# A change to a kernel

A Trainium2 kernel in Tile. Each change is traced through the code before it is run; then its result is given, and at the end why.

## The inputs

From the reference program:

~~~python
D_MODEL = 1024
BATCH = 1
SEQ = 256
DEPTH = 2
HEAD_DIM = 64
N_MOBA_HEADS = D_MODEL // (2 * HEAD_DIM)
N_DSA_HEADS = D_MODEL // (2 * HEAD_DIM)
MOBA_WIDTH = N_MOBA_HEADS * HEAD_DIM
DSA_WIDTH = N_DSA_HEADS * HEAD_DIM
MIX_WIDTH = MOBA_WIDTH + DSA_WIDTH
ROPE_THETA = 500000.0
ROPE_DIM = HEAD_DIM // 4
MOBA_BLOCK = 256
MOBA_TOPK = 3
MOBA_Q_CHUNK = 32
N_IDX_HEADS = 8
IDX_DIM = 64
DSA_TOPK = 256
DSA_Q_CHUNK = 64
D_FF = 2816
CONV_WIDTH = 3
NORM_EPS = 1e-6
N_MOD = 6
PROJ_WIDTH = 3 * MOBA_WIDTH + 3 * DSA_WIDTH + N_IDX_HEADS * IDX_DIM + IDX_DIM + N_IDX_HEADS
kernel_name = "moba_dsa_hymba_hybrid_block"
_drawn_inputs = setup_inputs
def setup_inputs(seed: int = 0) -> dict:
    key = jax.random.key(seed)
    ks = jax.random.split(key, 20)
    f32 = jnp.float32
    nrm = lambda k, shape, s: jax.random.normal(k, shape, f32) * s
    return {
        "x": nrm(ks[0], (BATCH, SEQ, D_MODEL), 1.0),
        "c": nrm(ks[1], (BATCH, D_MODEL), 1.0),
        "w_ada": nrm(ks[2], (DEPTH, D_MODEL, N_MOD * D_MODEL), 0.5 * D_MODEL ** -0.5),
        "b_ada": nrm(ks[3], (DEPTH, N_MOD * D_MODEL), 0.02),
        "g_pre_mix": 1.0 + nrm(ks[4], (DEPTH, D_MODEL), 0.02),
        "w_in": nrm(ks[5], (DEPTH, D_MODEL, PROJ_WIDTH), D_MODEL ** -0.5),
        "g_moba_out": 1.0 + nrm(ks[6], (DEPTH, MOBA_WIDTH), 0.1),
        "g_dsa_out": 1.0 + nrm(ks[7], (DEPTH, DSA_WIDTH), 0.1),
        "w_out": nrm(ks[8], (DEPTH, MIX_WIDTH, D_MODEL), MIX_WIDTH ** -0.5),
        "g_post_mix": 1.0 + nrm(ks[9], (DEPTH, D_MODEL), 0.02),
        "g_pre_ffn": 1.0 + nrm(ks[10], (DEPTH, D_MODEL), 0.02),
        "w_up_act": nrm(ks[11], (DEPTH, D_MODEL, D_FF), D_MODEL ** -0.5),
        "w_up_lin": nrm(ks[12], (DEPTH, D_MODEL, D_FF), D_MODEL ** -0.5),
        "w_conv": nrm(ks[13], (DEPTH, CONV_WIDTH, D_FF), CONV_WIDTH ** -0.5),
        "b_conv": nrm(ks[14], (DEPTH, D_FF), 0.02),
        "w_down": nrm(ks[15], (DEPTH, D_FF, D_MODEL), D_FF ** -0.5),
        "g_post_ffn": 1.0 + nrm(ks[16], (DEPTH, D_MODEL), 0.02),
    }
def setup_inputs(seed=0):
    import zlib
    import numpy as np
    out = dict(_drawn_inputs(seed))
    spreads = {}
    factors = {'g_post_mix': 5.087, 'g_pre_ffn': 4.181, 'b_conv': 5.425, 'g_post_ffn': 15.418}
    for name, (base, spread) in spreads.items():
        noise = np.random.default_rng([zlib.crc32(name.encode()), seed]).standard_normal(out[name].shape)
        drawn = base * np.exp(spread * noise) if base else spread * noise
        out[name] = __import__('jax').numpy.asarray(drawn.astype(out[name].dtype))
    for name, factor in factors.items():
        out[name] = (out[name] * factor).astype(out[name].dtype)
    return out
~~~

## The kernel

This version passes the check below.

~~~python
from contextlib import ExitStack
import numpy as np
import concourse.bass as bass
import concourse.tile as tile
from concourse import mybir
from concourse._compat import with_exitstack
from concourse.masks import make_identity
F32 = mybir.dt.float32
F32R = mybir.dt.float32r
BF = mybir.dt.bfloat16
AF = mybir.ActivationFunctionType
OP = mybir.AluOpType
AX = mybir.AxisListType
D = 1024
S = 256
DEPTH = 2
HD = 64
FF = 2816
NF = FF // 128
EPS = 1e-6
TOPK = 64
NEG = -1.0e30
FILL = -1.0e38
MARK = -3.0e38
_QI, _KI = 3072, 3584
CHUNKS = [
    ("ia", list(range(_QI, _QI + 256)) + list(range(_KI, _KI + 36))),
    ("ib", list(range(_QI + 256, _QI + 512)) + list(range(_KI + 36, _KI + 72))),
] + [(n, list(range(512 * i, 512 * i + 512))) for i, n in enumerate(("mq", "mk", "mv", "dq", "dk", "dv"))]
CCOLS = dict(CHUNKS)
STREAM = DEPTH * (6 * D * D + D * 3656 + D * D + 3 * D * FF)
class Background:
    def __init__(self):
        self.chains = {}
    def add(self, chain, gen):
        self.chains.setdefault(chain, []).append([gen, 0])
    def tick(self):
        for c in list(self.chains.values()):
            if c:
                c[0][1] -= 1
                self._advance(c)
    def _advance(self, c):
        while c and c[0][1] <= 0:
            try:
                c[0][1] = next(c[0][0]) or 1
            except StopIteration:
                c.pop(0)
    def run(self, main):
        for _ in main:
            self.tick()
    def drain(self, *names):
        while any(self.chains.get(n) for n in names):
            self.tick()
@with_exitstack
def trunk(ctx: ExitStack, tc, plan, x, c, stream, small, rope, out):
    nc = tc.nc
    pool = lambda name, **k: ctx.enter_context(tc.tile_pool(name=name, **k))
    con = pool("con", bufs=1)
    wrk = pool("wrk", bufs=2)
    wts = pool("wts", bufs=4)
    ps = pool("ps", bufs=1, space=bass.MemoryType.PSUM)
    bg = Background()
    def bank(i):
        return ps.tile([128, 512], F32, name=f"b{i}", tag=f"b{i}")
    tps = {"free": [6, 7], "n": 0}
    def tp_bank():
        tps["n"] += 1
        return bank(tps["free"][tps["n"] % len(tps["free"])])
    def t2(dt=F32):
        return wrk.tile([128, 512], dt, name="t2", tag="t2", bufs=11)
    def big(name, dt=F32):
        return wrk.tile([128, 4, S], dt, name=name, tag="big", bufs=7)
    def tiny(n):
        return wrk.tile([128, n], F32, name=f"tiny{n}", tag=f"tiny{n}", bufs=8)
    st = {"off": 0, "behind": ()}
    def load(*units):
        n = sum(u[3] for u in units)
        t = wts.tile([128, 2048], F32, name="raw", tag="raw", bufs=6)
        nc.sync.dma_start(t[:, :n], bass.AP(tensor=stream.tensor, offset=stream.offset + st["off"],
                                            ap=[[n, 128], [1, n]]))
        st["off"] += 128 * n
        plan.append(units)
        r, o = [], 0
        for u in units:
            r.append(t[:, o:o + u[3]])
            o += u[3]
        return r
    def split(raw, where=None):
        n = raw.shape[-1]
        if where is None:
            hi = wts.tile([128, 1024], F32R, name="wh", tag="wh", bufs=5)
            lo = wts.tile([128, 1024], F32R, name="wl", tag="wl", bufs=5)
        else:
            hi = big("dh", F32R).rearrange("p a b -> p (a b)")
            lo = big("dl", F32R).rearrange("p a b -> p (a b)")
        with ExitStack() as behind:
            for ins in st["behind"]:
                behind.enter_context(tc.issue_after(ins))
            nc.scalar.activation(out=hi[:, :n], in_=raw, func=AF.Copy)
            nc.vector.tensor_tensor(out=lo[:, :n], in0=raw, in1=hi[:, :n].bitcast(F32), op=OP.subtract)
        return hi, lo
    xt = con.tile([128, 2, D], F32, name="xt")
    ct = con.tile([128, 8], F32, name="ct")
    smt = con.tile([128, DEPTH, 176], F32, name="smt")
    rt = con.tile([128, 2, 4, 16], F32, name="rt")
    nc.scalar.dma_start(ct, c.rearrange("b (p k) -> p (b k)", p=128))
    ident = con.tile([128, 128], F32, name="ident")
    make_identity(nc, ident)
    cs = con.tile([128, 8], F32, name="cs")
    nc.scalar.activation(out=cs, in_=ct, func=AF.Silu)
    cs32 = con.tile([128, 8, 32], F32, name="cs32")
    nc.vector.tensor_copy(cs32, cs[:, :, None].to_broadcast([128, 8, 32]))
    negi = con.tile([128, 128], BF, name="negi")
    nc.vector.tensor_scalar(out=negi, in0=ident, scalar1=NEG, scalar2=None, op0=OP.mult)
    late = con.tile([128, 256], F32, name="late")
    nc.gpsimd.memset(late, 0.0)
    nc.gpsimd.affine_select(out=late[:, 128:], in_=late[:, 128:], pattern=[[-1, 128]],
                            compare_op=OP.is_ge, fill=1.0, base=0, channel_multiplier=1)
    lateb = con.tile([128, 128], BF, name="lateb")
    nc.vector.tensor_copy(lateb, late[:, 128:])
    fill = con.tile([128, 256], F32, name="fill")
    nc.vector.tensor_scalar(out=fill, in0=late, scalar1=FILL, scalar2=None, op0=OP.mult)
    mhalf = con.tile([128, 1], F32, name="mhalf")
    nc.gpsimd.memset(mhalf, -0.5)
    mods = [con.tile([128, 48], F32, name=f"mod{l}") for l in range(DEPTH)]
    def scol(l, name):
        o = {"b_ada": 0, "g_pre_mix": 48, "g_pre_ffn": 56, "g_post_mix": 64, "g_post_ffn": 72,
             "g_moba": 80, "g_dsa": 84, "w0": 88, "w1": 110, "w2": 132, "bc": 154}[name]
        return smt[:, l, o:]
    def gemv(l, chunks, b, gap, first=0):
        nch = len(chunks)
        nk = 4 // nch
        p = bank(b)
        for i in range(8 // nk):
            r = load(("a", l, (chunks, i * nk, nk), 2048))[0]
            for k in range(nk):
                kt = i * nk + k
                for j in range(nch):
                    g = k * nch + j
                    nc.tensor.matmul(p[32 * g:32 * g + 32, :], lhsT=cs32[:, kt, :],
                                     rhs=r[:, 512 * g:512 * g + 512], start=i == 0, stop=i == 8 // nk - 1)
            if i >= first:
                yield gap
        e = t2()
        nc.scalar.activation(out=e, in_=p, func=AF.Copy)
        yield 2
        q = bank(b)
        for j in range(4):
            nc.tensor.transpose(q[:, 128 * j:128 * j + 128], e[:, 128 * j:128 * j + 128], ident)
        qv = q.rearrange("p (a g r) -> p g a r", a=4, g=4)[:, :, :, 0]
        m = mods[l][:, 4 * chunks[0]:4 * (chunks[-1] + 1)].rearrange("p (g a) -> p g a", a=4)
        bv = scol(l, "b_ada")[:, 4 * chunks[0]:4 * (chunks[-1] + 1)].rearrange("p (g a) -> p g a", a=4)
        nc.vector.tensor_tensor(out=m, in0=qv[:, :nch], in1=bv, op=OP.add)
        for k in range(1, nk):
            nc.vector.tensor_tensor(out=m, in0=qv[:, k * nch:(k + 1) * nch], in1=m, op=OP.add)
    def gemv_v(l, j0, j1, gap):
        for j in range(j0, j1, 2):
            r = load(("v_a", l, j, 2048))[0]
            for i in range(2):
                ri = r[:, 1024 * i:1024 * i + 1024]
                nc.vector.scalar_tensor_tensor(out=ri, in0=ri, scalar=1.0, in1=crow, op0=OP.mult, op1=OP.mult,
                                               accum_out=mods[l][:, j + i:j + i + 1])
                yield gap
        nc.vector.tensor_tensor(out=mods[l][:, j0:j1], in0=mods[l][:, j0:j1],
                                in1=scol(l, "b_ada")[:, j0:j1], op=OP.add)
    def pre_scale(l, which):
        a = wrk.tile([128, 8], F32, name="prescale", tag="prescale", bufs=2)
        o = 8 if which == "mix" else 32
        nc.vector.scalar_tensor_tensor(out=a, in0=mods[l][:, o:o + 8], scalar=1.0,
                                       in1=scol(l, "g_pre_" + which)[:, :8], op0=OP.add, op1=OP.mult)
        return a, mods[l][:, o - 8:o]
    def gate_rows(l, which):
        o = 16 if which == "mix" else 40
        gc = wrk.tile([128, 8], F32, name="gatecol", tag="gatecol", bufs=2)
        nc.vector.tensor_tensor(out=gc, in0=mods[l][:, o:o + 8],
                                in1=scol(l, "g_post_" + which)[:, :8], op=OP.mult)
        g = wrk.tile([128, D], F32, name="gate", tag="gate", bufs=1)
        spread(g, gc)
        return g
    def spread(rows, cols):
        for b in range(2):
            p = tp_bank()
            for j in range(4):
                k = 4 * b + j
                nc.tensor.transpose(p[:, 128 * j:128 * j + 128],
                                    cols[:, k:k + 1].to_broadcast([128, 128]), ident)
            nc.scalar.activation(out=rows[:, 512 * b:512 * b + 512], in_=p, func=AF.Copy)
    def rstd(parts, n):
        s = tiny(2)
        for i, a in enumerate(parts):
            junk = t2(BF)
            nc.scalar.activation(out=junk, in_=a, func=AF.Square, scale=float(n) ** -0.5,
                                 accum_out=s[:, i:i + 1])
        r = tiny(1)
        if len(parts) == 1:
            nc.gpsimd.tensor_scalar(out=r, in0=s[:, 0:1], scalar1=EPS, scalar2=None, op0=OP.add)
        else:
            nc.gpsimd.tensor_scalar(out=r, in0=s[:, 0:1], scalar1=s[:, 1:2], scalar2=EPS, op0=OP.add, op1=OP.add)
        r2 = tiny(1)
        nc.gpsimd.tensor_tensor(out=r2, in0=r, in1=mhalf, op=OP.pow)
        return r2
    def hT_tiles():
        return (wrk.tile([128, 8, S], F32R, name="hh", tag="hh", bufs=2),
                wrk.tile([128, 8, S], F32R, name="hl", tag="hl", bufs=2))
    def turn4(x, b):
        p = bank(b)
        for j in range(4):
            nc.tensor.transpose(p[:, 128 * j:128 * j + 128], x[:, 128 * j:128 * j + 128], ident)
        return p
    def to_T(p, t, k0, scale, bias, hh, hl, on_act=False):
        f = t2()
        for j in range(4):
            pj, fj = p[:, 128 * j:128 * j + 128], f[:, 128 * j:128 * j + 128]
            if on_act:
                a = nc.scalar.activation(out=fj, in_=pj, func=AF.Identity, scale=scale[:, j:j + 1],
                                     bias=bias[:, j:j + 1])
            elif bias is None:
                nc.vector.tensor_scalar(out=fj, in0=pj, scalar1=scale[:, j:j + 1], scalar2=None, op0=OP.mult)
            else:
                nc.vector.tensor_scalar(out=fj, in0=pj, scalar1=scale[:, j:j + 1],
                                        scalar2=bias[:, j:j + 1], op0=OP.mult, op1=OP.add)
        ks = slice(k0, k0 + 4)
        tt = slice(128 * t, 128 * t + 128)
        fv = f.rearrange("p (k t) -> p k t", k=4)
        if on_act:
            nc.vector.tensor_copy(hh[:, ks, tt], fv)
        else:
            a = nc.scalar.activation(out=hh[:, ks, tt], in_=fv, func=AF.Copy)
        d = nc.vector.tensor_tensor(out=hl[:, ks, tt], in0=fv, in1=hh[:, ks, tt].bitcast(F32), op=OP.subtract)
        return a.ins, d.ins
    def stat(t):
        return rstd([xt[:, t, :512], xt[:, t, 512:]], D)
    def norm_T(t, r, banks):
        xn = [t2(), t2()]
        for h in range(2):
            nc.vector.tensor_scalar(out=xn[h], in0=xt[:, t, 512 * h:512 * h + 512], scalar1=r, scalar2=None,
                                    op0=OP.mult)
        return [turn4(xn[h], banks[h]) for h in range(2)]
    def mod_T(p, t, scale, bias, hh, hl):
        i = [to_T(p[h], t, 4 * h, scale[:, 4 * h:], bias[:, 4 * h:], hh, hl, on_act=h == 1) for h in (1, 0)]
        return i[1][0], i[1][1]
    def residual(t, y, g):
        r = rstd(y, D)
        d = [t2(), t2()]
        for h in range(2):
            nc.vector.tensor_tensor(out=d[h], in0=y[h], in1=g[:, 512 * h:512 * h + 512], op=OP.mult)
        yield
        for h in range(2):
            xh = xt[:, t, 512 * h:512 * h + 512]
            nc.vector.scalar_tensor_tensor(out=xh, in0=d[h], scalar=r, in1=xh, op0=OP.mult, op1=OP.add)
        yield
    def boundary(ys, g, scale, bias, hh, hl, filler):
        r0, r1 = residual(0, ys[0], g), residual(1, ys[1], g)
        next(r0)
        next(r0)
        next(r1)
        s0 = stat(0)
        next(r1)
        p0 = norm_T(0, s0, (4, 5))
        filler()
        s1 = stat(1)
        mod_T(p0, 0, scale, bias, hh, hl)
        p1 = norm_T(1, s1, (6, 4))
        return mod_T(p1, 1, scale, bias, hh, hl)
    def rope_out(p, dst, t, is_q, nh):
        i = 0 if is_q else 2
        nc.scalar.activation(out=dst[:, :, 16:], in_=p[:, :, 16:], func=AF.Copy, scale=0.125 if is_q else 1.0)
        a = wrk.tile([128, 8, 16], F32, name="ra", tag="ra", bufs=2)[:, :nh]
        b = wrk.tile([128, 8, 16], F32, name="rb", tag="rb", bufs=2)[:, :nh]
        cosv = rt[:, t, i, :][:, None, :].to_broadcast([128, nh, 16])
        sinv = rt[:, t, i + 1, :][:, None, :].to_broadcast([128, nh, 16])
        nc.vector.tensor_tensor(out=a, in0=p[:, :, :16], in1=cosv, op=OP.mult)
        nc.vector.tensor_tensor(out=b[:, :, :8], in0=p[:, :, 8:16], in1=sinv[:, :, :8], op=OP.mult)
        nc.vector.tensor_tensor(out=b[:, :, 8:], in0=p[:, :, :8], in1=sinv[:, :, 8:], op=OP.mult)
        nc.vector.tensor_tensor(out=dst[:, :, :16], in0=a, in1=b, op=OP.add)
    def heads_T(src, dst, t):
        yield 4
        p = tp_bank()
        for j in range(4):
            nc.tensor.transpose(p[:, 128 * j:128 * j + 128], src[:, 128 * j:128 * j + 128], ident)
        nc.vector.tensor_copy(dst[:, :, 128 * t:128 * t + 128], p.rearrange("p (j t) -> p j t", j=4))
    acc = {"n": 0}
    def project_units(l, name):
        n = len(CCOLS[name])
        per = 2 if n == 512 else 3
        u = [("w", l, (name, k, min(per, 8 - k)), min(per, 8 - k) * n) for k in range(0, 8, per)]
        return [u[i:i + 2] for i in range(0, len(u), 2)]
    def project(l, name, hh, hl, nbanks, done):
        n = len(CCOLS[name])
        w = []
        for us in project_units(l, name):
            for u, raw in zip(us, first.pop(0) if first else load(*us)):
                hi, lo = split(raw)
                w += [(hi[:, j * n:j * n + n], lo[:, j * n:j * n + n]) for j in range(u[2][2])]
        for t in range(2):
            tt = slice(128 * t, 128 * t + 128)
            a = bank(acc["n"] % nbanks)
            acc["n"] += 1
            for k in range(8):
                for i, (l_, r_) in enumerate(((hh, 0), (hl, 0), (hh, 1))):
                    nc.tensor.matmul(a[:, :n], lhsT=l_[:, k, tt], rhs=w[k][r_],
                                     start=k == 0 and i == 0, stop=k == 7 and i == 2)
                yield
            done(t, a[:, :n])
    def indexer(t, qiT, kiT, wi, res):
        nk = 128 * (t + 1)
        nh = 512 // nk
        sc = wrk.tile([128, 256], F32, name="iscore", tag="iscore", bufs=2)[:, :nk]
        first = True
        for b in range(4 // nh):
            pp = [bank(4), bank(5)]
            for j in range(nh):
                for par in range(2):
                    o = 64 * par
                    nc.tensor.matmul(pp[par][:, j * nk:j * nk + nk],
                                     lhsT=qiT[o:o + 64, b * nh + j, 128 * t:128 * t + 128],
                                     rhs=kiT[o:o + 64, :nk], start=True, stop=True)
            for par in range(2):
                r = t2()
                nc.scalar.activation(out=r, in_=pp[par], func=AF.Relu)
                for j in range(nh):
                    h = 2 * (b * nh + j) + par
                    nc.vector.scalar_tensor_tensor(out=sc, in0=r[:, j * nk:j * nk + nk], scalar=wi[:, h:h + 1],
                                                   in1=fill[:, 256 - nk:] if first else sc,
                                                   op0=OP.mult, op1=OP.add)
                    first = False
            yield 3
        m8 = tiny(8)
        for _ in range(TOPK // 8):
            nc.vector.max(out=m8, in_=sc)
            nc.vector.match_replace(out=sc, in_to_replace=m8, in_values=sc, imm_value=MARK)
            yield 1
        mask = wrk.tile([128, 256], BF, name="mask", tag="mask", bufs=2)[:, :nk]
        nc.vector.scalar_tensor_tensor(out=mask, in0=sc, scalar=-2.0e38, in1=late[:, 256 - nk:],
                                       op0=OP.is_gt, op1=OP.max)
        res[t] = mask
    def attend(qT, kT, v, masks, finish):
        sets = [(0, 0), (1, 0), (1, 1)]
        outs = {}
        live = {}
        def scores(i):
            t, b = sets[i]
            nk = 128 * (t + 1)
            nh = 512 // nk
            mask = masks[t] if masks is not None else None
            pp = [bank(4 + par).rearrange("p (h k) -> p h k", h=nh) for par in range(2)]
            for pv in pp:
                if mask is None:
                    nc.tensor.matmul(pv[:, :, nk - 128:], lhsT=negi,
                                     rhs=lateb[:, None, :].to_broadcast([128, nh, 128]),
                                     start=True, stop=False, skip_group_check=True)
                else:
                    nc.tensor.matmul(pv, lhsT=negi, rhs=mask[:, None, :].to_broadcast([128, nh, nk]),
                                     start=True, stop=False, skip_group_check=True)
            for j in range(nh):
                for par in range(2):
                    q = 64 * par
                    nc.tensor.matmul(pp[par][:, j, :], lhsT=qT[q:q + 64, b * nh + j, 128 * t:128 * t + 128],
                                     rhs=kT[q:q + 64, b * nh + j, :nk], start=False, stop=True,
                                     skip_group_check=True)
            for par in range(2):
                pv = pp[par]
                nm = tiny(4)[:, :nh]
                nc.vector.tensor_reduce(out=nm, in_=pv, axis=AX.X, op=OP.max, negate=True)
                e = t2()
                ev = e.rearrange("p (h k) -> p h k", h=nh)
                sm = tiny(4)[:, :nh]
                for j in range(nh):
                    nc.scalar.activation(out=ev[:, j, :], in_=pv[:, j, :], func=AF.Exp, bias=nm[:, j:j + 1],
                                         accum_out=sm[:, j:j + 1])
                rs = wrk.tile([128, 4], F32, name="rs", tag="rs", bufs=4)[:, :nh]
                nc.vector.reciprocal(out=rs, in_=sm)
                live[i, par] = [e, rs]
        def turn(i, par):
            e = live[i, par][0]
            tp = tp_bank()
            for j in range(4):
                nc.tensor.transpose(tp[:, 128 * j:128 * j + 128], e[:, 128 * j:128 * j + 128], ident)
            eT = t2()
            nc.scalar.activation(out=eT, in_=tp, func=AF.Copy)
            live[i, par][0] = eT
        def values(i, par):
            t, b = sets[i]
            nb = t + 1
            nh = 4 // nb
            eT, rs = live.pop((i, par))
            if t not in outs:
                outs[t] = wrk.tile([128, 512], F32, name="o", tag="o", bufs=3)
            o = outs[t].rearrange("p (j r d) -> p j r d", r=2, d=HD)[:, b * nh:b * nh + nh, par, :]
            po = tp_bank()
            for j in range(nh):
                h = 2 * (b * nh + j) + par
                for k in range(nb):
                    nc.tensor.matmul(po[:, 64 * j:64 * j + 64],
                                     lhsT=eT[:, 128 * (j * nb + k):128 * (j * nb + k) + 128],
                                     rhs=v[:, 2 * k:2 * k + 2, :].rearrange("p a b -> p (a b)")[:, 64 * h:64 * h + 64],
                                     start=k == 0, stop=k == nb - 1)
            nc.vector.tensor_tensor(out=o, in0=po[:, :64 * nh].rearrange("p (h d) -> p h d", d=HD),
                                    in1=rs[:, :, None].to_broadcast([128, nh, HD]), op=OP.mult)
        for i in range(len(sets)):
            scores(i)
            if i:
                values(i - 1, 0)
                values(i - 1, 1)
                if sets[i - 1][0] != sets[i][0]:
                    bg.add("out", finish(sets[i - 1][0], outs[sets[i - 1][0]]))
            yield 4
            turn(i, 0)
            yield 1
            turn(i, 1)
            yield 1
        values(len(sets) - 1, 0)
        values(len(sets) - 1, 1)
        bg.add("out", finish(1, outs[1]))
    def group_out(t, o, g, k0, hh, hl):
        r = rstd([o], 512)
        on = t2()
        nc.vector.tensor_scalar(out=on, in0=o, scalar1=r, scalar2=None, op0=OP.mult)
        yield 4
        tps["n"] += 1
        to_T(turn4(on, tps["free"][tps["n"] % len(tps["free"])]), t, k0, g, None, hh, hl)
    def mm3(y, hh, hl, wh, wl, first, last):
        nc.tensor.matmul(y, lhsT=hh, rhs=wh, start=first, stop=False)
        nc.tensor.matmul(y, lhsT=hl, rhs=wh, start=False, stop=False)
        nc.tensor.matmul(y, lhsT=hh, rhs=wl, start=False, stop=last)
    def ffn_load(l, i, raws):
        raws.extend(load(("u", l, i, 1024), ("v", l, i, 1024)))
        raws.extend(load(("d", l, i, 1024), ("u", l, i + 1, 1024)))
        raws.extend(load(("v", l, i + 1, 1024), ("d", l, i + 1, 1024)))
    def half(a, h):
        return a[:, 512 * h:512 * h + 512]
    nc.scalar.dma_start(smt, small)
    crow = con.tile([128, D], F32, name="crow")
    tps["free"] = [6]
    spread(crow, cs)
    tps["free"] = [6, 7]
    turned = None
    for i, _ in enumerate(gemv(0, (0, 1, 2, 3), 7, 1)):
        if i == 3:
            nc.sync.dma_start(xt[:, 0, :], x[0, :128, :])
            turned = norm_T(0, stat(0), (4, 5))
        if i == 7:
            first = [load(*u) for u in project_units(0, "ia")]
            nc.sync.dma_start(xt[:, 1, :], x[0, 128:, :])
            nc.sync.dma_start(rt, rope)
    hh, hl = hT_tiles()
    scale, bias = pre_scale(0, "mix")
    mod_T(turned, 0, scale, bias, hh, hl)
    mod_T(norm_T(1, stat(1), (6, 7)), 1, scale, bias, hh, hl)
    for l in range(DEPTH):
        qiT = big("qT")
        kiT = wrk.tile([128, S], F32, name="kiT", tag="kiT", bufs=1)
        qs, kis, wis = {}, {}, {}
        def idx_out(b, t, a):
            if b == 0:
                qs[t] = t2()
                kis[t] = wrk.tile([128, 128], F32, name="ki", tag="ki", bufs=2)
                wis[t] = wrk.tile([128, 8], F32, name="wi", tag="wi", bufs=2)
            q, ki = qs[t], kis[t]
            rope_out(a[:, :256].rearrange("p (h d) -> p h d", d=HD),
                     q[:, 256 * b:256 * b + 256].rearrange("p (h d) -> p h d", d=HD), t, True, 4)
            if b == 0:
                rope_out(a[:, None, 256:292], ki[:, None, :36], t, False, 1)
                return
            nc.scalar.activation(out=ki[:, 36:64], in_=a[:, 256:284], func=AF.Copy)
            nc.scalar.activation(out=wis[t], in_=a[:, 284:292], func=AF.Copy, scale=8.0 ** -0.5)
            nc.vector.tensor_copy(ki[:, 64:], ki[:, :64])
            bg.add("T", heads_T(q, qiT, t))
            bg.add("T", ki_T(ki, t))
        def ki_T(ki, t):
            p = tp_bank()
            nc.tensor.transpose(p[:, :128], ki, ident)
            nc.vector.tensor_copy(kiT[:, 128 * t:128 * t + 128], p[:, :128])
            yield 1
        def qk_done(dst, is_q):
            def f(t, a):
                r = t2()
                rope_out(a.rearrange("p (h d) -> p h d", d=HD), r.rearrange("p (h d) -> p h d", d=HD), t, is_q, 8)
                bg.add("T", heads_T(r, dst, t))
            return f
        def v_done(dst):
            def f(t, a):
                nc.scalar.activation(out=dst[:, 2 * t:2 * t + 2, :], in_=a.rearrange("p (a b) -> p a b", a=2),
                                     func=AF.Copy)
            return f
        def run_project(name, done):
            bg.run(project(l, name, hh, hl, 3, done))
        oh, ol = hT_tiles()
        run_project("ia", lambda t, a: idx_out(0, t, a))
        run_project("ib", lambda t, a: idx_out(1, t, a))
        if l == 0:
            bg.add("ada", gemv_v(l, 16, 32, 4))
        bg.add("ada", gemv(l, (8, 9), 3, 10))
        masks = {}
        mqT, mkT, mv = big("qT"), big("kT"), big("v")
        run_project("mq", qk_done(mqT, True))
        bg.drain("T")
        for t in range(2):
            bg.add("att", indexer(t, qiT, kiT, wis[t], masks))
        run_project("mk", qk_done(mkT, False))
        run_project("mv", v_done(mv))
        bg.drain("T")
        bg.add("att", attend(mqT, mkT, mv, None, lambda t, o: group_out(t, o, scol(l, "g_moba"), 0, oh, ol)))
        dqT, dkT, dv = big("qT"), big("kT"), big("v")
        run_project("dq", qk_done(dqT, True))
        run_project("dk", qk_done(dkT, False))
        run_project("dv", v_done(dv))
        bg.drain("T", "ada", "att", "out")
        gate = gate_rows(l, "mix")
        bg.add("att", attend(dqT, dkT, dv, masks, lambda t, o: group_out(t, o, scol(l, "g_dsa"), 4, oh, ol)))
        ys = [[bank(0), bank(1)], [bank(2), bank(3)]]
        wo = {}
        def out_rows(tiles, k0, k1, half_major):
            for k in range(k0, k1):
                if k not in wo:
                    for kk, raw in zip((k, k + 1), load(("o", l, k, 1024), ("o", l, k + 1, 1024))):
                        wo[kk] = split(raw)
                for t in tiles if half_major is False else ():
                    tt = slice(128 * t, 128 * t + 128)
                    for h in range(2):
                        mm3(ys[t][h], oh[:, k, tt], ol[:, k, tt], half(wo[k][0], h), half(wo[k][1], h),
                            k == 0, k == 7)
                        yield
            for t in tiles if half_major else ():
                tt = slice(128 * t, 128 * t + 128)
                for h in range(2):
                    for k in range(k0, k1):
                        mm3(ys[t][h], oh[:, k, tt], ol[:, k, tt], half(wo[k][0], h), half(wo[k][1], h),
                            k == 0, k == 7)
                        yield
        bg.run(out_rows((0, 1), 0, 4, False))
        bg.drain("att", "out")
        bg.run(out_rows((0, 1), 4, 6, None))
        raws = []
        ffn_load(l, 0, raws)
        ffn0 = [split(raws.pop(0), "ffn0") for _ in range(3)]
        bg.run(out_rows((0, 1), 4, 8, True))
        filler = gemv(l, (10, 11), 7, 30, first=3)
        tps["free"] = [6]
        hh, hl = hT_tiles()
        scale, bias = pre_scale(l, "ffn")
        def fill_in():
            bg.add("ada", filler)
            bg.tick()
        st["behind"] = boundary(ys, gate, scale, bias, hh, hl, fill_in)
        w0, w1, w2, bc = (scol(l, n) for n in ("w0", "w1", "w2", "bc"))
        ys = [[bank(0), bank(1)], [bank(2), bank(3)]]
        pend = []
        def up(i, res):
            p = bank(4 + (i + 1) % 2)
            if i % 2 == 0 and i:
                ffn_load(l, i, raws)
            if i > 2:
                st["behind"] = ()
            for s in range(2):
                hi, lo = split(raws.pop(0)) if i else ffn0[s]
                for k in range(8):
                    kk = slice(128 * k, 128 * k + 128)
                    mm3(p[:, 256 * s:256 * s + 256], hi[:, kk], lo[:, kk], hh[:, k, :], hl[:, k, :],
                        k == 0, k == 7)
                    if k % 2:
                        yield
            dh, dl = split(raws.pop(0), "d") if i else ffn0[2]
            ff = t2()
            z, av = ff[:, :S], ff[:, S:]
            ahl = t2(F32R)
            ah, al = ahl[:, :S], ahl[:, S:]
            nc.scalar.activation(out=z, in_=p[:, :256], func=AF.Identity, scale=w2[:, i:i + 1], bias=bc[:, i:i + 1])
            nc.vector.scalar_tensor_tensor(out=z[:, 1:], in0=p[:, :255], scalar=w1[:, i:i + 1], in1=z[:, 1:],
                                           op0=OP.mult, op1=OP.add)
            nc.vector.scalar_tensor_tensor(out=z[:, 2:], in0=p[:, :254], scalar=w0[:, i:i + 1], in1=z[:, 2:],
                                           op0=OP.mult, op1=OP.add)
            nc.scalar.activation(out=z, in_=z, func=AF.Gelu_apprx_tanh)
            nc.vector.tensor_tensor(out=av, in0=p[:, 256:], in1=z, op=OP.mult)
            nc.scalar.activation(out=ah, in_=av, func=AF.Copy)
            nc.vector.tensor_tensor(out=al, in0=av, in1=ah.bitcast(F32), op=OP.subtract)
            pend.append((i, ah, al, dh, dl))
        def down(items, tiles):
            for t in tiles:
                tt = slice(128 * t, 128 * t + 128)
                for h in range(2):
                    for i, ah, al, dh, dl in items:
                        mm3(ys[t][h], ah[:, tt], al[:, tt], half(dh, h), half(dl, h), i == 0, i == NF - 1)
                        yield
        for i in range(NF):
            if i == 4 and l + 1 < DEPTH:
                bg.add("ada", gemv_v(l + 1, 0, 32, 6))
            bg.run(up(i, None))
            if i < NF - 2 and len(pend) > 1:
                bg.run(down([pend.pop(0)], (0, 1)))
        bg.drain("ada")
        gate = gate_rows(l, "ffn")
        bg.run(down(pend, (0, 1)))
        tps["free"] = [6, 7]
        if l + 1 < DEPTH:
            hh, hl = hT_tiles()
            scale, bias = pre_scale(l + 1, "mix")
            boundary(ys, gate, scale, bias, hh, hl, lambda: None)
        else:
            for t in range(2):
                for i, _ in enumerate(residual(t, ys[t], gate)):
                    if i:
                        for h in range(2):
                            q = nc.sync if h == 0 else nc.scalar
                            q.dma_start(out[0, 128 * t:128 * t + 128, 512 * h:512 * h + 512],
                                        xt[:, t, 512 * h:512 * h + 512])
def _layout(a, plan):
    parts = []
    for units in plan:
        blocks = []
        for kind, l, key, n in units:
            if kind == "a":
                chunks, k0, k = key
                b = a["w_ada"][l].reshape(128, 8, 6 * D)[:, k0:k0 + k, 512 * chunks[0]:512 * (chunks[-1] + 1)]
            elif kind == "v_a":
                w = a["w_ada"][l][:, 128 * key:128 * key + 256].reshape(128, 8, 2, 128)
                b = w.transpose(3, 2, 1, 0)
            elif kind == "w":
                name, k0, k = key
                w = a["w_in"][l].reshape(8, 128, -1)[k0:k0 + k]
                b = w[:, :, CCOLS[name]].transpose(1, 0, 2)
            elif kind == "o":
                b = a["w_out"][l][128 * key:128 * key + 128]
            elif kind in "uv":
                w = a["w_up_act" if kind == "u" else "w_up_lin"][l].reshape(8, 128, FF)
                b = w[:, :, 128 * key:128 * key + 128].transpose(1, 0, 2)
            else:
                b = a["w_down"][l][128 * key:128 * key + 128]
            blocks.append(b.reshape(128, n))
        parts.append((blocks[0] if len(blocks) == 1 else np.concatenate(blocks, axis=1)).reshape(-1))
    stream = np.concatenate(parts)
    assert stream.size == STREAM
    return stream
def _small(a):
    def col(v):
        return v.reshape(DEPTH, -1, 128).transpose(2, 0, 1)
    return np.concatenate(
        [col(a[n]) for n in ("b_ada", "g_pre_mix", "g_pre_ffn", "g_post_mix", "g_post_ffn",
                             "g_moba_out", "g_dsa_out")]
        + [col(a["w_conv"][:, j]) for j in range(3)] + [col(a["b_conv"])], axis=2)
def _rope_table():
    f = np.float32
    pos = np.arange(S, dtype=f)
    inv = f(500000.0) ** (-np.arange(0, 16, 2, dtype=f) / f(16))
    ang = pos[:, None] * inv[None, :]
    co, si = np.cos(ang).astype(f), np.sin(ang).astype(f)
    cc, ss = np.concatenate([co, co], 1), np.concatenate([-si, si], 1)
    tab = np.stack([cc * f(0.125), ss * f(0.125), cc, ss], axis=1)
    return np.ascontiguousarray(tab.reshape(2, 128, 4, 16).transpose(1, 0, 2, 3))
def kernel(**inputs):
    import concourse.bacc as _bacc
    from concourse.bass_utils import run_bass_kernel_spmd as _run
    a = {k: np.ascontiguousarray(v) for k, v in inputs.items()}
    ins = {"x": a["x"], "c": a["c"], "stream": None, "small": _small(a), "rope": _rope_table()}
    nc = _bacc.Bacc("TRN2", target_bir_lowering=False, num_devices=1)
    arrays, args = {}, []
    for name, v in ins.items():
        if v is not None:
            v = arrays[f"in_{name}_dram"] = np.ascontiguousarray(v)
        shape = (STREAM,) if v is None else v.shape
        args.append(nc.dram_tensor(f"in_{name}_dram", shape, F32, kind="ExternalInput").ap())
    args.append(nc.dram_tensor("out_0_dram", (1, S, D), F32, kind="ExternalOutput").ap())
    plan = []
    with tile.TileContext(nc) as tc:
        trunk(tc, plan, *args)
    arrays["in_stream_dram"] = _layout(a, plan)
    r = _run(nc, [arrays], core_ids=[0])
    return r.results[0]["out_0_dram"]
~~~

## The check

Each version is built for the chip and then run in the instruction-level simulator with its race detector on. The run must end, and the outputs must be finite and agree with the reference within bounds. A version can fail by a data race, a semaphore race, a deadlock, NaN or inf, wrong values, a read of memory that it has not written, or a refusal by the build. The simulator fills memory that was never written with NaN and refuses most reads of bytes that still belong to an earlier tile. Tile gives a tile its slot at its first write; tiles of one tag take their slots in the order in which the code first writes them, while other ready work may be reordered; a deadlock over slots is found when the kernel is built.

## Change 1, to the kernel above

~~~diff
--- before.py
+++ after.py
@@ -27,7 +27,7 @@
     ("ia", list(range(_QI, _QI + 256)) + list(range(_KI, _KI + 36))),
     ("ib", list(range(_QI + 256, _QI + 512)) + list(range(_KI + 36, _KI + 72))),
 ] + [(n, list(range(512 * i, 512 * i + 512))) for i, n in enumerate(("mq", "mk", "mv", "dq", "dk", "dv"))]
-CCOLS = dict(CHUNKS)
+CCOLS = dict(CHUNKS, lin=list(range(512)))
 STREAM = DEPTH * (6 * D * D + D * 3656 + D * D + 3 * D * FF)
 class Background:
     def __init__(self):
@@ -278,19 +278,19 @@
         p = tp_bank()
         for j in range(4):
             nc.tensor.transpose(p[:, 128 * j:128 * j + 128], src[:, 128 * j:128 * j + 128], ident)
-        nc.vector.tensor_copy(dst[:, :, 128 * t:128 * t + 128], p.rearrange("p (j t) -> p j t", j=4))
+        nc.scalar.copy(dst[:, :, 128 * t:128 * t + 128], p.rearrange("p (j t) -> p j t", j=4))
     acc = {"n": 0}
     def project_units(l, name):
         n = len(CCOLS[name])
         per = 2 if n == 512 else 3
-        u = [("w", l, (name, k, min(per, 8 - k)), min(per, 8 - k) * n) for k in range(0, 8, per)]
+        u = [("b" if name == "lin" else "w", l, (name, k, min(per, 8 - k)), min(per, 8 - k) * n) for k in range(0, 8, per)]
         return [u[i:i + 2] for i in range(0, len(u), 2)]
-    def project(l, name, hh, hl, nbanks, done):
+    def project(l, name, hh, hl, nbanks, done, first=()):
         n = len(CCOLS[name])
         w = []
         for us in project_units(l, name):
             for u, raw in zip(us, first.pop(0) if first else load(*us)):
-                hi, lo = split(raw)
+                hi, lo = raw if isinstance(raw, tuple) else split(raw)
                 w += [(hi[:, j * n:j * n + n], lo[:, j * n:j * n + n]) for j in range(u[2][2])]
         for t in range(2):
             tt = slice(128 * t, 128 * t + 128)
@@ -424,6 +424,10 @@
         nc.tensor.matmul(y, lhsT=hl, rhs=wh, start=False, stop=False)
         nc.tensor.matmul(y, lhsT=hh, rhs=wl, start=False, stop=last)
     def ffn_load(l, i, raws):
+        if i < 4:
+            raws.extend(load(("u", l, i, 1024), ("d", l, i, 1024)))
+            raws.extend(load(("u", l, i + 1, 1024), ("d", l, i + 1, 1024)))
+            return
         raws.extend(load(("u", l, i, 1024), ("v", l, i, 1024)))
         raws.extend(load(("d", l, i, 1024), ("u", l, i + 1, 1024)))
         raws.extend(load(("v", l, i + 1, 1024), ("d", l, i + 1, 1024)))
@@ -483,10 +487,10 @@
                 nc.scalar.activation(out=dst[:, 2 * t:2 * t + 2, :], in_=a.rearrange("p (a b) -> p a b", a=2),
                                      func=AF.Copy)
             return f
-        def run_project(name, done):
-            bg.run(project(l, name, hh, hl, 3, done))
+        def run_project(name, done, first=()):
+            bg.run(project(l, name, hh, hl, 3, done, first))
         oh, ol = hT_tiles()
-        run_project("ia", lambda t, a: idx_out(0, t, a))
+        run_project("ia", lambda t, a: idx_out(0, t, a), first)
         run_project("ib", lambda t, a: idx_out(1, t, a))
         if l == 0:
             bg.add("ada", gemv_v(l, 16, 32, 4))
@@ -531,9 +535,9 @@
         bg.run(out_rows((0, 1), 0, 4, False))
         bg.drain("att", "out")
         bg.run(out_rows((0, 1), 4, 6, None))
+        first = [[split(raw, "lin" if g < 1 or u < 1 else None) for u, raw in enumerate(load(*us))]
+                 for g, us in enumerate(project_units(l, "lin"))]
         raws = []
-        ffn_load(l, 0, raws)
-        ffn0 = [split(raws.pop(0), "ffn0") for _ in range(3)]
         bg.run(out_rows((0, 1), 4, 8, True))
         filler = gemv(l, (10, 11), 7, 30, first=3)
         tps["free"] = [6]
@@ -546,21 +550,36 @@
         w0, w1, w2, bc = (scol(l, n) for n in ("w0", "w1", "w2", "bc"))
         ys = [[bank(0), bank(1)], [bank(2), bank(3)]]
         pend = []
+        lin = [wrk.tile([128, 512], F32, name="lin", tag="o", bufs=3).rearrange("p (j t) -> p j t", j=2)
+               for _ in range(2)]
+        def lin_T(r, t):
+            yield 4
+            p = turn4(r, 6)
+            for j in range(2):
+                nc.scalar.activation(out=lin[j][:, :, 128 * t:128 * t + 128],
+                                     in_=p[:, 256 * j:256 * j + 256].rearrange("p (j t) -> p j t", j=2),
+                                     func=AF.Copy)
+        def lin_done(t, a):
+            r = t2()
+            nc.scalar.activation(out=r, in_=a, func=AF.Copy)
+            bg.add("lin", lin_T(r, t))
+        acc["n"] = 0
+        bg.run(project(l, "lin", hh, hl, 2, lin_done, first))
         def up(i, res):
             p = bank(4 + (i + 1) % 2)
-            if i % 2 == 0 and i:
+            if i % 2 == 0:
                 ffn_load(l, i, raws)
             if i > 2:
                 st["behind"] = ()
-            for s in range(2):
-                hi, lo = split(raws.pop(0)) if i else ffn0[s]
+            for s in range(2 if i > 3 else 1):
+                hi, lo = split(raws.pop(0))
                 for k in range(8):
                     kk = slice(128 * k, 128 * k + 128)
                     mm3(p[:, 256 * s:256 * s + 256], hi[:, kk], lo[:, kk], hh[:, k, :], hl[:, k, :],
                         k == 0, k == 7)
                     if k % 2:
                         yield
-            dh, dl = split(raws.pop(0), "d") if i else ffn0[2]
+            dh, dl = split(raws.pop(0), "d")
             ff = t2()
             z, av = ff[:, :S], ff[:, S:]
             ahl = t2(F32R)
@@ -571,7 +590,7 @@
             nc.vector.scalar_tensor_tensor(out=z[:, 2:], in0=p[:, :254], scalar=w0[:, i:i + 1], in1=z[:, 2:],
                                            op0=OP.mult, op1=OP.add)
             nc.scalar.activation(out=z, in_=z, func=AF.Gelu_apprx_tanh)
-            nc.vector.tensor_tensor(out=av, in0=p[:, 256:], in1=z, op=OP.mult)
+            nc.vector.tensor_tensor(out=av, in0=p[:, 256:] if i > 3 else lin[i // 2][:, i % 2, :], in1=z, op=OP.mult)
             nc.scalar.activation(out=ah, in_=av, func=AF.Copy)
             nc.vector.tensor_tensor(out=al, in0=av, in1=ah.bitcast(F32), op=OP.subtract)
             pend.append((i, ah, al, dh, dl))
@@ -615,9 +634,9 @@
             elif kind == "v_a":
                 w = a["w_ada"][l][:, 128 * key:128 * key + 256].reshape(128, 8, 2, 128)
                 b = w.transpose(3, 2, 1, 0)
-            elif kind == "w":
+            elif kind in "wb":
                 name, k0, k = key
-                w = a["w_in"][l].reshape(8, 128, -1)[k0:k0 + k]
+                w = a["w_in" if kind == "w" else "w_up_lin"][l].reshape(8, 128, -1)[k0:k0 + k]
                 b = w[:, :, CCOLS[name]].transpose(1, 0, 2)
             elif kind == "o":
                 b = a["w_out"][l][128 * key:128 * key + 128]
~~~

### Trace

1. The hunks, in order.
- `CCOLS` gains `lin`, columns 0..511.
- `heads_T`: the PSUM evacuation into `dst` (tag `big`) moves from VectorE to `nc.scalar.copy`.
- `project_units`: kind `"b"` for `lin`. `project` takes `first` as a parameter and accepts (hi, lo) tuples.
- `ffn_load`: for i < 4, two loads of (u, d), no `v`.
- `run_project` passes `first`; only `"ia"` receives the outer `first`.
- `ffn0` is removed; `first` becomes four splits of the `lin` weights (tags `raw`, `big`, `wh`, `wl`).
- New `lin` tiles (tag `o`, bufs 3), `lin_T` (bank 6), `lin_done` (tag `t2`), a projection on banks 0 and 1, chain `"lin"`.
- `up`: loads at i = 0 too; one weight pass for i ≤ 3; `av` reads `lin[i // 2]` for i ≤ 3.
- `_layout`: kind `"b"` reads `w_up_lin`.

2. Stream size. `v` units 0..3 leave: 4 × 128 × 1024 elements per layer. `lin` adds 4 units of 2 × 512 = 1024 columns on 128 partitions, the same count, so `STREAM` holds. In `_layout`, `kind in "wb"` catches `"b"`; `w_up_lin[l].reshape(8, 128, -1)[k0:k0 + 2]` at columns 0..511 gives (128, 2, 512), n = 1024, as `project` slices it.

3. `first` at layer 1. `project` does `first.pop(0) if first`, twice for `lin` (two groups), on the same list object the loop holds. The list is empty when layer 1 calls `run_project("ia", ..., first)`, so it loads. Layer 0's `ia` has units k = 0, 3, 6 in two groups, matching the two preloads.

4. `nc.scalar.copy` reads an fp32 PSUM tile and writes an fp32 SBUF view [128, 4, 128]; ScalarE may read PSUM, and Tile orders it after the transposes. Its ScalarE neighbours (`rope_out` copies, splits) wait on nothing that follows it.

5. Can `wh`/`wl` (bufs 5) lock? At the new splits `wo[0..3]` are finished and `wo[4..7]` are live, read by the later `out_rows((0, 1), 4, 8, True)`. The condition `g < 1 or u < 1` sends (0,0), (0,1), (1,0) to `big` and only (1,1) to `wh`: 4 + 1 = 5 slots. In `big` (bufs 7) these take 6 tiles, and `dqT`, `dkT`, `dv` have their last readers before `bg.drain("att", "out")`. In `up(0)`, the `d` split needs 2 `big` slots, freed by the `lin` matmuls that precede it. For `up(0)`, `up(1)`: `dh`, `dl` twice, 4 tiles, plus 2 at `up(2)`; `down` pops one pair each trip. No cycle.

6. Tag `o`: both attention outputs are consumed by `group_out` before the drain of `"out"`, so two `lin` tiles fit in 3 slots. Tag `raw`: two `lin` loads, each split at once.

7. Banks 0 and 1. `ys = [[bank(0), bank(1)], ...]` is created first, then `project` makes new `b0`, `b1` tiles (acc 0, 1). Slots go at first write: the `lin` accumulators are written first, read by `lin_done`, and released; `ys` is first written in `down` after `up(1)`. The previous `ys` are read in `boundary`, before. Order of first writes is acyclic. Bank 6 is free: `boundary` has consumed its `norm_T(1, s1, (6, 4))` tile, and `filler` holds bank 7.

8. Layout. `r` is [token, 512 features]; `turn4` puts feature chunk j at columns 128j. `lin[j][:, :, 128t:...]` takes chunks 2j and 2j + 1, so `lin[i // 2][:, i % 2, :]` is chunk i over 256 tokens, matching what `p[:, 256:]` held. `raws` pop order for i < 4 is u0, d0, u1, d1, one `u` and one `d` per trip; from i = 4 it is u, v, d. Both agree with the loads.

9. Who writes `lin[0][:, 0, 128:256]` before `up(0)` reads it? No `bg.drain("lin")` appears, so only ticks advance the chain. `bg.add` sets the counter to 0. `bg.run` ticks once per yield of the main generator.
- t = 0: `done(0, ...)` runs after the 8th yield and adds `lin_T(r, 0)`. The t = 1 loop gives 8 ticks. Tick 1: counter −1, `next` returns 4. Ticks 2, 3, 4: 3, 2, 1. Tick 5: 0, the body is traced, the generator ends. Tokens 0..127 are written.
- t = 1: `done(1, ...)` runs after the last yield; `project` ends with no further tick. Counter 0.

10. Ticks in `up(0)`. `range(2 if i > 3 else 1)` gives s = 0 only; `if k % 2: yield` yields at k = 1, 3, 5, 7, four ticks. Tick 1: −1, `next` returns 4. Tick 2: 3. Tick 3: 2. Tick 4: 1. The counter never reaches 0, so the body of `lin_T(r, 1)` is not traced. The generator then resumes and traces
`nc.vector.tensor_tensor(out=av, in0=... lin[i // 2][:, i % 2, :], in1=z, op=OP.mult)`,
reading `lin[0][:, 0, 0:256]`. Columns 128..255 have no earlier writer under the name `lin`. With two passes there would have been 8 ticks; one pass gives 4, one short of the 5 needed.

11. The write arrives at the first tick of `up(1)` (counter 0). After `up(0)`, `len(pend) > 1` is false, so no `down` adds ticks in between. Traced after the read, the write becomes a write-after-read dependency and waits for it: there is no race, only a read ahead of the write. Trips 1, 2, 3 read `lin[0][:, 1, :]`, `lin[1][:, 0, :]`, `lin[1][:, 1, :]` after that tick and are sound.

12. What those bytes hold. Tag `o` in layer 0 has had four tiles (two per `attend`) over 3 slots, each written over all 512 columns by `values`. `lin[0]` got its slot at the t = 0 copy, which wrote elements 0..127 and 256..383 only. Elements 128..255 most likely still belong to an earlier `o` tile, and the simulator refuses such a read. Had the slot been fresh, the read would be of memory that was never written instead.

13. Remaining places. The removed `ffn0` block takes no ordering with it; the splits of `up(0..2)` now fall under `st["behind"]`, edges to `boundary` instructions that come earlier and do not depend on them. For i ≤ 3 `p[:, 256:]` is neither written nor read. SBUF use does not grow: `lin` reuses tag `o` at the same size.

14. Weighing. Slots, banks and stream size close, so the build should succeed. The fault of step 10 is fixed at trace time and holds on every schedule: in layer 0, `up(0)` reads half of `lin[0][:, 0, :]` before `lin_T(r, 1)` writes it. The forecast is a refused read of bytes left by an earlier `o` tile; NaN or wrong values are the lesser outcomes.

Verdict before the run: it reads memory that it has not written, or goes out of bounds (chance of passing: 3 in 100).

### Result

The version read memory that it had not written, or went out of bounds.

~~~text
RuntimeError: Attempt to read data for sbuf tensor lin_1871 (id: 363) accessed memory that's potentially conflicting with
  - o_1077 (line 388, id: 206)
~~~

## Trying a fix

Steps 9 to 12 found it: tensor `lin_1871` (id 363) is `lin[0]`, read by `up(0)` before `lin_T(r, 1)` writes it; `o_1077` (id 206, line 388) is an earlier tile of tag `o`. The repair must empty chain `"lin"` before `up(0)`.

~~~diff
--- before.py
+++ after.py
@@ -566,4 +566,5 @@
         acc["n"] = 0
         bg.run(project(l, "lin", hh, hl, 2, lin_done, first))
+        bg.drain("lin")
         def up(i, res):
             p = bank(4 + (i + 1) % 2)
~~~

The drain gives `lin_T(r, 1)` its five ticks, so all 256 columns of both `lin` tiles are written ahead of every read, in both layers. The same ticks advance `filler`, but 16 + 5 stays below its gap of 30. No tile is added, and bank 6 has no other user there. The slot counts of tags `big`, `wh` and `o` close as before. The remaining risk is a hidden value or race fault. Chance of passing: 91 in 100.

The patched version passed the check.

The run confirms the missing writes as the fault: one added drain passes the check, though the patched version was not run on a chip. It cures the read and keeps the rest of the change. The transposes of `lin_T(r, 1)` are now traced before the matmuls of `up(0)`. The chain need be empty only ahead of the `av` product of `up(0)`; a drain there would also put the writes before the read. "all 256 columns of both `lin` tiles": each tile has 512, two chunks of 256 tokens.

## Why change 1 failed

The rule comes from the code: `Background` traces a chain's body only when ticks bring its counter to 0 or below, and Tile orders conflicting accesses as they are traced. A read traced before its write therefore gets no wait for it. Before the change these lines needed no tick: the second pass of `up` itself wrote `p[:, 256:]` ahead of the `av` product, in one generator.

A chip would be harmed too: by the code's order, tokens 128..255 of chunk 0 would be multiplied by leftover data instead of the linear projection.

The trace in hindsight. Step 10 decided it, on the counters of step 9, and step 12 named the earlier `o` tile as the likely content. Step 5 is false in two details. At the new splits only `wo[4]` and `wo[5]` are live, since `out_rows((0, 1), 4, 6, None)` loads one pair; `wo[6]` and `wo[7]` are split afterwards, in `out_rows((0, 1), 4, 8, True)`, and the total of 5 `wh`/`wl` slots still holds. Also, `down` pops no pair after `up(0)` or after the last two trips, so three pairs, 6 of the 7 `big` slots, are live at the end. Steps 5 and 6 also place two last reads too early: the 16 ticks of `out_rows((0, 1), 0, 4, False)` leave the last `values`, which reads `dv`, and the second `group_out` to `bg.drain("att", "out")` itself, which still comes ahead of the new splits. The result settles the doubt of step 12: the read was refused, so no NaN arose. The failing version built and ran, so the slots did not lock, and the patched version passes with the same loads, splits and banks.

To carry over. When a change makes a main generator read a tile that a `bg.add` chain writes, count the ticks between the add and the read (yields under `bg.run`, and those of `bg.tick` and `bg.drain`) against the sum of the delays that the body yields before the write, plus one, and more if other bodies are queued ahead of it in the chain; or find a `bg.drain` of that chain ahead of the read; recount when the same change shortens the loop that supplies the ticks.
